# A change to a kernel

A Trainium2 kernel in raw Bass. Each change is traced through the code before it is run; then its result is given, and at the end why.

## The inputs

From the reference program:

~~~python
D_MODEL = 1024
BATCH = 1
SEQ = 256
DEPTH = 2
N_EVEN = (DEPTH + 1) // 2
N_ODD = DEPTH // 2
RMS_EPS = 1e-6
A_HEADS = 8
A_KV_HEADS = 2
A_HEAD_DIM = 64
A_WINDOW = 128
B_HEADS = 4
B_KEY_DIM = 64
B_VAL_DIM = 128
B_GATE_RANK = 16
B_GATE_TAU = 16.0
B_CHUNK = 64
C_HEADS = 8
C_HEAD_DIM = 128
C_BLOCK = 256
C_TOPK = 3
C_ROW_BLOCK = 128
REL_BUCKETS = 32
REL_MAX_DIST = 128
REL_HEADS = 8
MOE_GROUPS = 4
MOE_EXPERTS_PER_GROUP = 8
MOE_EXPERTS = MOE_GROUPS * MOE_EXPERTS_PER_GROUP
MOE_TOPK = 2
MOE_HIDDEN = 512
MOE_ROW_BLOCK = 128
EVEN_SPLITS = (A_HEADS * A_HEAD_DIM, A_KV_HEADS * A_HEAD_DIM, A_KV_HEADS * A_HEAD_DIM,
               B_HEADS * B_KEY_DIM, B_HEADS * B_KEY_DIM, B_HEADS * B_VAL_DIM,
               B_HEADS * B_VAL_DIM, B_GATE_RANK)
EVEN_IN = sum(EVEN_SPLITS)
EVEN_MIX = A_HEADS * A_HEAD_DIM + B_HEADS * B_VAL_DIM
ODD_MIX = C_HEADS * C_HEAD_DIM
DEPTH_2 = 1
NSA_HEADS = 8
NSA_KV_GROUPS = 2
NSA_HEAD_DIM = 64
CMP_LEN = 32
CMP_STRIDE = 16
def setup_inputs(seed=0):
    out = dict(first_inputs(seed))
    for name, value in second_inputs(seed + 1).items():
        if name != "x":
            out[name + "_2"] = value
    return out
def setup_inputs(seed=0):
    import zlib
    import numpy as np
    out = dict(_drawn_inputs(seed))
    spreads = {}
    factors = {'a_q_norm': 3.801,
     'a_k_norm': 2.677,
     'a_sinks': 3.364,
     'c_q_norm': 8.0,
     'c_k_norm': 5.949,
     'moe_b_group': 4.232,
     'moe_b_expert': 3.59,
     'attn_norm_2': 5.194,
     'cmp_pos_2': 28.352,
     'hg_norm_2': 32.728,
     'ffn_norm_2': 11.629,
     'b_grp_2': 9.439,
     'b_rtr_2': 35.191,
     'final_norm_2': 26.838}
    for name, (base, spread) in spreads.items():
        noise = np.random.default_rng([zlib.crc32(name.encode()), seed]).standard_normal(out[name].shape)
        drawn = base * np.exp(spread * noise) if base else spread * noise
        out[name] = jnp.asarray(drawn.astype(out[name].dtype))
    for name, factor in factors.items():
        out[name] = (out[name] * factor).astype(out[name].dtype)
    return out
~~~

## The kernel

This version passes the check below. Parts that the changes do not touch are left out, as marked.

~~~python
import math
import concourse.bass as bass
from concourse import mybir
F32 = mybir.dt.float32
I32 = mybir.dt.int32
ALU = mybir.AluOpType
ACT = mybir.ActivationFunctionType
AX = mybir.AxisListType
P = 128
TOK = 256
TILES = TOK // P
D = 1024
DC = D // P
E = 32
# ... lines 15 to 17 left out
BLOCK = 64
SEATS = BLOCK // TILES
PICKS = 2 * P
# ... lines 21 to 23 left out
CHUNK = 64
CHUNKS = TOK // CHUNK
# ... lines 26 to 29 left out
LEVELS = (32, 16, 8, 4, 2, 1)
ROPE_DIM = 16
ROPE_THETA = 500000.0
CMP_LEN, CMP_STRIDE = 32, 16
N_CMP = (TOK - CMP_LEN) // CMP_STRIDE + 1
HEADS = 8
# ... lines 36 to 54 left out
class Experts:
# ... lines 56 to 77 left out
    def load_down(self, sp, slot, u, pair):
        sp.dma_start(self.slots[slot][2].rearrange("p (half c) n -> p half c n", half=2), self.w2[u, pair]).then_inc(self.w2_landed[slot], 16)
    def load_router(self, sp):
        for dst, src in self.router:
            sp.dma_start(dst, src).then_inc(self.rt_landed, 16)
# ... lines 83 to 87 left out
def expert_stage(nc, stage, experts, x, h, hT, gate1, scale2, shift2, gate2, norm_w, consts, mem, ps, x_banks, turn_banks, following=None, store=None,
# ... lines 89 to 94 left out
    selw, sorted_x = mem["selw"], mem["sorted_x"]
    flat_hT = hT.rearrange("p c n -> p (c n)")
    xT = flat_hT.rearrange("p (t c n) -> p t c n", t=TILES, c=DC)
    sel = [flat_hT[:, t * D:t * D + PICKS] for t in range(TILES)]
# ... lines 99 to 102 left out
    xw, row = mem["xw"], norm_w.tile
    cols, halves, total, rs, floor = norm_w.cols, norm_w.halves, norm_w.total, norm_w.root, norm_w.floor
    wT, shT = cols[:, 0], cols[:, 1]
    bank_acc, bank_H, bank_T, bank_G, bank_Y = ps[0:4], ps[4], ps[5], ps[6], ps[7]
    rt_landed, w1_landed, w3_landed, w2_landed = experts.rt_landed, experts.w1_landed, experts.w3_landed, experts.w2_landed
    out_made, x_kept, squared, root_asked, root_done, root_ready, rows_ready = (
        sem(n) for n in ("out_made", "x_kept", "squared", "root_asked", "root_done", "root_ready", "rows_ready"))
# ... lines 110 to 112 left out
    sel_built, selw_built, gathered, sorted_act, sorted_dve = (sem(n) for n in ("sel_built", "selw_built", "gathered", "sorted_act", "sorted_dve"))
    starts_ready, xw_ready, first_dve = sem("starts"), sem("xw"), sem("first_dve")
# ... lines 115 to 128 left out
    picks, later = small[:, 1:3, :], [sorted_x[:, i, 0, 0:TILES * E] for i in range(2)]
    RANK, FIRST, COUNT = (bank_T[:, i * TILES * E:(i + 1) * TILES * E] for i in range(3))
    PLACE, OFFSET = bank_Y[:, 0:TILES * E], bank_T[:, 0:NR]
    HALF = FF // 2
    H1 = [bank[:, 0:HALF] for bank in (bank_H, bank_G)]
# ... lines 134 to 140 stand in the diff
        return eng.value_load(nsteps[0:1, 0:1], min_val=1, max_val=ROUNDS)
    def wait_sorted(eng, n):
        eng.wait_ge((sorted_act, sorted_dve)[n % 2], n // 2 + 1)
    def sync(sp, loads=None):
        sp.wait_ge(out_made, 4)
# ... lines 146 to 150 left out
        with sp.Fori(0, rounds) as r:
# ... lines 152 to 154 left out
            def refill_up(k, off):
                slot, u, pair, done = off % 3, off % 2, k * 3 + off // 2, r * E + k * 6 + (off - 2)
# ... lines 157 to 194 left out
        for half in range(2):
# ... lines 196 to 198 left out
    def tensor(pe):
# ... lines 200 to 221 left out
        for n, (t, c) in enumerate(GATHERS):
            if c == 0:
                pe.wait_ge(rows_ready, t + 1)
# ... lines 225 to 231 stand in the diff
                for half in range(2):
                    m = nc.tensor.matmul(out[64 * half:64 * half + 64, :], xw[:, u, c, :],
                                         w[:, c, half * HALF:(half + 1) * HALF],
                                         start=(c == 0), stop=(c == DC - 1), skip_group_check=True)
            m.then_inc(used, 1)
        def up_first(e, u, slot, nth, fresh=False):
            pe.wait_ge(xw_ready, e + 1)
# ... lines 239 to 266 left out
        def scatter(q):
# ... lines 268 to 270 left out
            for t in range(TILES):
                for half in range(2):
                    nc.tensor.matmul(bank_acc[2 * t + half][:, :], selT[:, t, :], y[:, half, :], start=False, stop=False,
                                     skip_group_check=True).then_inc(scattered[2 * t + half], 1)
# ... lines 275 to 321 left out
    def copy_y(eng_copy, u, half):
        return eng_copy(y[BLOCK * u:BLOCK * (u + 1), half, :], bank_Y[64 * half:64 * half + 64, :])
    def gate_y(u, half):
        rows = slice(64 * half, 64 * half + 64)
        return nc.vector.tensor_tensor(y[BLOCK * u:BLOCK * (u + 1), half, :], bank_Y[rows, :],
                                       gate2[rows, half * 512:half * 512 + 512], ALU.mult)
# ... lines 328 to 338 stand in the diff
            nc.scalar.activation(h[:, t, c * 512:(c + 1) * 512], x[:, t, c * 512:(c + 1) * 512], ACT.Square,
                                 accum_out=halves[:, t, c:c + 1]).then_inc(squared, 1)
# ... lines 341 to 343 left out
        def keep_turned(t):
            act.wait_ge(x_turned, 2 * t + 1)
            nc.scalar.copy(xT[:, t, 0:4, :], turn_banks[2 * t].rearrange("p (c n) -> p c n", c=4)).then_inc(xT_act, 1)
# ... lines 347 to 350 left out
        def normed(out, rows, c):
# ... lines 352 to 366 left out
        nc.scalar.activation(scalars[:, 42:44], scalars[:, 40:42], ACT.Exp).then_inc(exp_done, 1)
# ... lines 368 to 377 stand in the diff
        act.wait_ge(steps_ready, 1)
        rounds = steps(act)
        def window(u, at):
            for t in range(TILES):
                start = act.value_load(starts[0:1, t, bass.ds(at, 1)], min_val=0, max_val=PICKS)
                m = nc.scalar.copy(xw[:, u, :, t * SEATS:(t + 1) * SEATS], sorted_x[:, :, t, bass.ds(start, SEATS)])
            m.then_inc(xw_ready, 1)
        with act.Fori(0, rounds) as r:
# ... lines 386 to 390 left out
            def result(e, u):
                if gate2 is None:
                    act.wait_ge(down_done, e + 1)
                    copy_y(nc.scalar.copy, u, 0).then_inc(y_copied[0], 1)
# ... lines 395 to 461 left out
    def vector(dve):
        link = Chain(dve, dve_step)
# ... lines 464 to 520 left out
        orders = order[:, 0:E].unsqueeze(1).to_broadcast([P, TILES, E])
# ... lines 522 to 556 left out
        def normed(out, rows, c):
            if shift2 is None:
                return nc.vector.tensor_scalar(out, rows, wT[:, c:c + 1], None, ALU.mult)
# ... lines 560 to 569 stand in the diff
        full, rnd = (scalars[:, c:c + 1] for c in (20, 21))
        link(nc.vector.tensor_reduce(full, COUNT, AX.X, ALU.max))
        link(nc.vector.tensor_scalar(rnd, full, float(SEATS), 1.0, ALU.is_gt, ALU.add))
# ... lines 573 to 668 left out
def host_constants():
# ... lines 670 to 681 left out
    c["after"] = ((i[:, None] > i[None, :]) & same).astype(f)
    dist = 255 - np.arange(SKEW)
    hot = (bucket_of(dist)[None, :] == np.arange(REL_BUCKETS)[:, None])
    for name, ok in (("hot_window", (dist >= 0) & (dist < A_WINDOW)), ("hot_causal", dist >= 0)):
# ... lines 686 to 694 stand in the diff
    rope = np.concatenate([np.cos(ang), np.sin(ang)], 1).astype(f)
    c["rope"] = rope.reshape(TILES, P, ROPE_DIM).transpose(1, 0, 2).reshape(P, -1)
    c["rope_cmp"] = np.zeros((P, ROPE_DIM), f)
    c["rope_cmp"][:N_CMP] = rope[np.arange(N_CMP) * CMP_STRIDE]
# ... lines 699 to 709 left out
        self.t, self.words, self.at = nc.alloc_sbuf_tensor("arena", [P, words], F32), words, 0
# ... lines 711 to 715 left out
    def take(self, shape, parts=P):
        self.at += math.prod(shape)
        assert self.at <= self.top, (self.at, self.top)
        return self.view(shape, self.at - math.prod(shape), parts)
# ... lines 720 to 727 left out
MB = 512
# ... lines 729 to 736 left out
        return arena.take([n, DC, MB]), arena.take([n, MB], parts=1)
    def load(self, sp, slots, u, col, landed):
        cols = bass.ds(col, MB)
        sp.dma_start(slots[0][:, u], self.wv[:, :, cols]).then_inc(landed, 16)
        sp.dma_start(slots[1][:, u], self.b[:, cols]).then_inc(landed, 16)
# ... lines 742 to 752 left out
    def finisher(self, stage, blocks, banks, consts, to=None):
# ... lines 754 to 756 left out
        self.m, self.blocks, self.banks, self.consts, self.to = m, blocks, banks, consts, to
# ... lines 758 to 774 left out
        self.tile, self.landed, self.n, self.marked = tile, stage.sem("norm_w"), 0, 0
# ... lines 776 to 779 left out
    def fetch(self, sp, w_row, mark=False):
        self.n += 1
        if mark:
            self.marked = self.n
        sp.dma_start(self.tile, w_row.partition_broadcast(P)).then_inc(self.landed, 16)
    def wait(self, eng):
        eng.wait_ge(self.landed, 16 * self.n)
# ... lines 787 to 790 left out
    mark = arena.at
# ... lines 792 to 795 left out
    arena.at = misc
    part = arena.take([2, MB])
    hot, rb = arena.take([2, SKEW], parts=REL_BUCKETS + 1), arena.take([HEADS], parts=REL_BUCKETS + 1)
    crep, rows, cols = arena.take([DC, 32]), arena.take([P], parts=ROWS), arena.take([2, 3, DC])
    paired = arena.take([HEADS], parts=REL_BUCKETS + 1)
    assert arena.at <= misc + 5 * D
    arena.at = misc + 5 * D
    table = arena.take([2, SKEW], parts=HEADS)
    ss, rs = norm_sums[:, 0:TILES], norm_sums[:, TILES:2 * TILES]
    bias, weight, sums = cols[:, 0, 0:2], cols[:, 0, 2], cols[:, 1, 0:2]
# ... lines 806 to 810 left out
    masked, heads_paired, made, kept_act, kept_dve = (sem(n) for n in ("masked", "heads_paired", "made", "kept_act", "kept_dve"))
# ... lines 812 to 951 left out
    arena.at = mark
# ... lines 953 to 962 left out
    def load(self, sp, i, out):
        for a in range(P // self.COPIES):
            src = bass.AP(self.scratch.tensor, i * HEADS * self.COPIES * SKEW + P - 1 - a * self.COPIES,
                          [[SKEW - 1, self.COPIES], [self.COPIES * SKEW, HEADS], [1, TOK]])
            sp.dma_start(out[a * self.COPIES:(a + 1) * self.COPIES], src).then_inc(self.landed[i], 16)
    def wait(self, eng, i):
        eng.wait_ge(self.landed[i], 16 * P // self.COPIES)
def norm_stage(nc, tag, x, out, norm_w, scale, shift, outT=None, ident=None, banks=None, store=None,
               loads=None, ready_too=None, chunked=False):
# ... lines 972 to 1058 left out
        def out(j):
            src, w, i, m, dst = pairs[j]
            return dst[:, i:i + m, :], banks[j % 8][0:w, 0:m * TOK].rearrange("p (m n) -> p m n", m=m)
# ... lines 1062 to 1073 left out
    def __init__(self, nc, tag, w, kc, width, arena, at=None, slots=2):
# ... lines 1075 to 1078 left out
    def load(self, sp, b, u):
        src = self.w[:, bass.ds(b * self.width, self.width)]
        sp.dma_start(self.wt[:, u], src.rearrange("(c p) n -> p c n", p=P)).then_inc(self.landed[u], 16)
    def fetch(self, sp):
        for u in range(min(self.slots, self.N)):
            self.load(sp, u, u)
def project_stage(nc, columns, inT, out, arena, banks, gate=None, add=False, ahead=None, tmp=None, side=None, first=None):
    stage = columns.stage
    sem = stage.sem
    mark = arena.at
# ... lines 1089 to 1170 left out
    arena.at = mark
# ... lines 1172 to 1174 left out
    mark = arena.at
# ... lines 1176 to 1225 left out
    arena.at = mark
def head_norm_stage(nc, tag, jobs, arena, finish=None, loads=None, gated=None):
    stage = Stage(nc, tag)
    sem = stage.sem
    mark = arena.at
# ... lines 1231 to 1286 left out
    arena.at = mark
def attend_stage(nc, tag, jobs, ident, arena, psum, side=None, bias_wait=None):
    stage = Stage(nc, tag)
    sem = stage.sem
    mark = arena.at
# ... lines 1292 to 1295 left out
    L, PT = arena.take([2, G, most]), arena.take([2, 2 * G, P])
    mx, sm, es, tmp = arena.take([3, G]), arena.take([3, G]), arena.take([3, G]), arena.take([G * max(j["hd"] for j in jobs)])
# ... lines 1298 to 1300 left out
        modulation, blocks, side_slots = side
# ... lines 1302 to 1417 left out
    arena.at = mark
GLA_HEADS, GLA_K, GLA_V, GLA_RANK = 4, 64, 128, 16
HG_HEADS, HG_K, HG_V = 4, 128, 128
# ... lines 1421 to 1423 left out
    mark = arena.at
# ... lines 1425 to 1453 left out
    arena.at = mark
def gla_stage(nc, tag, g, qT, kT, k, v, out, consts, arena, psum, banks):
    stage = Stage(nc, tag)
    sem = stage.sem
    mark = arena.at
    FC = GLA_HEADS * GLA_K // P
    W = GLA_HEADS * GLA_K
    eb, ei = arena.take([FC, TOK]), arena.take([FC, TOK])
    er = arena.take([TILES, W])
    AT = arena.take([2, 4, P])
    St = arena.take([CHUNKS - 1, FC, GLA_V])
    sums, exps, decayed, attn, masked, upd, states, outs, step = (
        sem(n) for n in ("sums", "exps", "decayed", "attn", "masked", "upd", "states", "outs", "dve"))
    Bs, Rs = banks[0][:, :].rearrange("p (f n) -> p f n", f=FC), banks[1][:, :].rearrange("p (t n) -> p t n", t=TILES)
    def U(c, rows, f):
        at = (c // 2) * FC * GLA_V + f * GLA_V
# ... lines 1470 to 1477 left out
                m = nc.tensor.matmul(Rs[:, t, :], consts["after"][:, :], g[:, t, :], start=True, stop=True)
# ... lines 1479 to 1544 left out
    arena.at = mark
class Forget:
    def __init__(self, nc, stage, lb_logits, z, f, k, g, gates, arena):
        W = HG_HEADS * HG_K
# ... lines 1549 to 1566 left out
        link = Chain(dve, self.step)
# ... lines 1568 to 1581 left out
def hgrn_stage(nc, tag, g, qT, kT, k, v, out, consts, arena, banks):
    stage = Stage(nc, tag)
    sem = stage.sem
    mark = arena.at
    H, W = HG_HEADS, HG_HEADS * HG_K
    U = H * TILES
    b, eb, er = arena.take([H, TOK]), arena.take([H, TOK]), arena.take([TILES, W])
    ex, ql, kl = (arena.take([2, H * TOK]) for _ in range(3))
    A, tmp = arena.take([U, P]), arena.take([U, P])
    St, dec = arena.take([CHUNKS - 1, H, HG_V]), arena.take([H, CHUNKS])
# ... lines 1592 to 1594 left out
    flat = lambda ap: ap.rearrange("p h n -> p (h n)")
# ... lines 1596 to 1603 left out
                m = nc.tensor.matmul(banks[2 + t][:, :], consts["after"][:, :], g[:, t, :], start=True, stop=True)
# ... lines 1605 to 1712 left out
    arena.at = mark
# ... lines 1714 to 1716 left out
    mark = arena.at
    half = ROPE_DIM // 2
# ... lines 1719 to 1735 left out
    arena.at = mark
# ... lines 1737 to 1739 left out
    mark = arena.at
    hd = 64
# ... lines 1742 to 1744 left out
    kc, tmp = arena.take([2, hd], parts=N_CMP), arena.take([4, 2, ROPE_DIM // 2], parts=N_CMP)
# ... lines 1746 to 1797 left out
    arena.at = mark
IN_2 = ((512, 1024), (0, 512), (1024, 1304), (1816, 2328), (1304, 1816), (2328, 2840), (2840, 3352), (3352, 3864), (3864, 4376),
        (4376, 4888), (4888, 5400))
class Ring:
# ... lines 1802 to 1806 left out
    def tile(self, n, kc, width):
        return self.wt[n % self.SLOTS][:, 0:kc * width].rearrange("p (c n) -> p c n", c=kc)
    def load(self, sp, n):
        src = self.loads[n]
        kc, width = src.shape[0] // P, src.shape[1]
        rows = "(p c) n -> p c n" if n < self.inputs else "(c p) n -> p c n"
        sp.dma_start(self.tile(n, kc, width), src.rearrange(rows, p=P)).then_inc(self.landed[n % self.SLOTS], 16)
    def wait(self, pe, n):
        pe.wait_ge(self.landed[n % self.SLOTS], 16 * (n // self.SLOTS + 1))
class OpenNorm:
# ... lines 1817 to 1819 left out
    def fetch(self, sp, i, src):
        n = src.shape[0] // D
        sp.dma_start(self.cols[:, i:i + n], src.rearrange("(i p c) -> p i c", p=P, c=DC)).then_inc(self.landed, 16)
        self.n += 1
    def wait(self, eng, n):
        eng.wait_ge(self.landed, 16 * n)
# ... lines 1826 to 1829 left out
class Blocks:
# ... lines 1831 to 1834 left out
        for item, u in order:
            self.nth[item] = 1 + sum(v == u for v in self.slot.values())
            self.slot[item] = u
    def tile(self, item):
        width = self.sources[item].shape[2]
        return self.slots[self.slot[item]][:, 0:DC * width].rearrange("p (c n) -> p c n", c=DC)
    def load(self, sp, item):
        sp.dma_start(self.tile(item), self.sources[item]).then_inc(self.landed[self.slot[item]], 16)
    def wait(self, pe, item):
        pe.wait_ge(self.landed[self.slot[item]], 16 * self.nth[item])
def second_mixer_stage(nc, ring, done, x, h, hT, w, opening, norm_w, consts, arena, psum, banks, plan, final_norm, store):
    stage = ring.stage
    sem = stage.sem
    mark = arena.at
    ident, upto, after = consts["ident"], consts["upto"], consts["after"]
    half = ROPE_DIM // 2
    HW = HG_HEADS * HG_K
    U = HG_HEADS * TILES
    N = IN_2[-1][1]
# ... lines 1854 to 1860 stand in the diff
    oT, hgT = arena.take([4, TOK]), arena.take([HG_HEADS, TOK])
    hqT, hkT = arena.take([HG_HEADS, TOK]), arena.take([HG_HEADS, TOK])
    b, eb = (arena.view([HG_HEADS, TOK], 4 * D + i * HG_HEADS * TOK, P) for i in range(2))
    er = arena.take([TILES, HW])
    dec = arena.take([HG_HEADS, CHUNKS])
    St = arena.take([CHUNKS - 1, HG_HEADS, HG_V])
# ... lines 1867 to 1873 left out
    PAIRS = CMP_LEN // 2
# ... lines 1875 to 1878 left out
    arena.at = here
# ... lines 1880 to 1886 stand in the diff
    g = hf
# ... lines 1888 to 1892 left out
    flat = lambda ap: ap.rearrange("p h n -> p (h n)")
# ... lines 1894 to 1904 left out
    scores, scaled, maxed, probs, normed, turned, pt_copied, outs, o_kept = (
        sem(n) for n in ("scores", "scaled", "maxed", "probs", "normed", "turned", "pt_copied", "outs", "o_kept"))
# ... lines 1907 to 1916 left out
    S = psum[:, 1024:2048].rearrange("p (i n) -> p i n", i=4)
# ... lines 1918 to 1923 left out
    with nc.Block() as block:
# ... lines 1925 to 1928 left out
        serve_sync, serve_tensor, serve_scalar, serve_vector, out_made, _ = expert_stage(
# ... lines 1930 to 1953 left out
        def _(pe):
# ... lines 1955 to 2089 left out
            def compare(n):
                if n < len(LEVELS):
                    pe.wait_ge(split, n + 1)
# ... lines 2093 to 2101 stand in the diff
                project(*QUARTERS[16 + n])
            project(*QUARTERS[23])
# ... lines 2104 to 2117 stand in the diff
                pe.wait_ge(c, BLOCKS)
            for c in range(2):
# ... lines 2120 to 2129 left out
            ring.wait(pe, BRH)
# ... lines 2131 to 2146 left out
            def out(t, c):
                ring.wait(pe, OUT + c)
                pe.wait_ge(mix_copied, 2 * t + 2)
                for k in range(DC):
                    m = nc.tensor.matmul(banks[(6, 7, 0, 1)[2 * t + c]], hT[:, k, t * P:(t + 1) * P], ring.tile(OUT + c, DC, 512)[:, k, :],
                                         start=(k == 0), stop=(k == DC - 1))
                m.then_inc(out_made, 1)
# ... lines 2154 to 2259 left out
        def _(dve):
# ... lines 2261 to 2353 left out
            def scale(u):
                nk, t, s, branch = keys_of(u)
                bias = (cbias[:, t, :] if branch == 0 else causal[:, TOK - nk:]).unsqueeze(1).to_broadcast([P, 4, nk])
# ... lines 2357 to 2362 left out
            def normalise(u):
# ... lines 2364 to 2371 left out
                nc.vector.tensor_tensor(L[:, u % 2, :, 0:nk], L[:, u % 2, :, 0:nk], r.unsqueeze(2).to_broadcast([P, 4, nk]),
                                        ALU.mult).then_inc(normed, 1)
# ... lines 2374 to 2395 left out
            def factors(n):
# ... lines 2397 to 2399 left out
                nc.vector.tensor_tensor(halves(kl[:, n % 2], m)[0], halves(flat(hkT), m)[0], e0, ALU.mult)
                link(nc.vector.tensor_tensor(halves(ql[:, n % 2], m)[1], halves(flat(hqT), m)[1], e1, ALU.mult))
# ... lines 2402 to 2416 stand in the diff
                dve.wait_ge(upd, 1)
                link(nc.vector.tensor_copy(St[:, 2], update(2)))
            def carry():
                decayed_by = lambda c: dec[:, :, c:c + 1].to_broadcast([P, HG_HEADS, HG_V])
# ... lines 2421 to 2477 left out
    arena.at = mark
# ... lines 2479 to 2486 left out
def first_mixer_stage(nc, blocks, done, x, h, hT, w, mod, mods, raw_dram, raw_kept, skewed, norm_w, ccol, consts, arena, psum, banks, plan, gate2,
# ... lines 2488 to 2490 left out
    mark = arena.at
    ident, upto, after = consts["ident"], consts["upto"], consts["after"]
    N = 2320
    W, FC = GLA_HEADS * GLA_K, 2
    experts = plan[2]
    shift2, scale2, gate1 = mod[:, 3 * D:4 * D], mod[:, 4 * D:5 * D], mod[:, 2 * D:3 * D]
    oT = mod[:, 0:2 * D].rearrange("p (c n) -> p c n", c=DC)
# ... lines 2498 to 2504 left out
    arena.at = FIRST_ROWS
    pr = arena.take([TILES, N])
    g, eb, ei, er = arena.take([TILES, W]), arena.take([FC, TOK]), arena.take([FC, TOK]), arena.take([TILES, W])
    St = arena.take([CHUNKS - 1, FC, GLA_V])
    bias = arena.take([HEADS, TOK])
    qT, kT, qbT = arena.take([4, TOK]), arena.take([2, TOK]), arena.take([FC, TOK])
    PT = arena.take([2, 8, P])
    part, btile = arena.take([2, MB]), arena.take([2, 2, MB])
    assert arena.at == FIRST_HIGH
    AT = PT[:, 0].rearrange("p (two n) k -> p two n k", two=2)
# ... lines 2515 to 2517 left out
    L = h.rearrange("p t (i n) -> p t i n", i=4)
    sq = PT.rearrange("p a b k -> p (a b k)")
    qa, ka, va, qb, kb = pr[:, :, 0:512], pr[:, :, 512:640], pr[:, :, 640:768], pr[:, :, 768:1024], pr[:, :, 1024:1280]
    vb, rb, ab = pr[:, :, 1280:1792], pr[:, :, 1792:2304], pr[:, :, 2304:2320]
# ... lines 2522 to 2532 left out
    scores, scaled, maxed, probs, normed, turned, pt_copied, outs, o_kept = (
        sem(n) for n in ("scores", "scaled", "maxed", "probs", "normed", "turned", "pt_copied", "outs", "o_kept"))
    summed, kb_turned, exped, decayed, attn, upd, masked, states, gla_outs, silu_done = (
        sem(n) for n in ("summed", "kb_turned", "exped", "decayed", "attn", "upd", "masked", "states", "gla_outs", "silu"))
    o_squared, o_asked, o_root, ob_ready, ob_turned, ob_copied, step, astep = (
        sem(n) for n in ("o_squared", "o_asked", "o_root", "ob_ready", "ob_turned", "ob_copied", "dve", "act"))
# ... lines 2539 to 2551 left out
    with nc.Block() as block:
# ... lines 2553 to 2559 left out
        def _(sp):
# ... lines 2561 to 2594 left out
            for dst, src in late:
                sp.dma_start(dst, src).then_inc(late_landed, 16)
# ... lines 2597 to 2613 left out
            wait_made(sp, "M", 9)
# ... lines 2615 to 2630 stand in the diff
        def _(pe):
            def bank_free(*item):
                i = place[item]
                if i >= 2:
                    pe.wait_ge(kept[i % 2], i // 2)
            def project(n, t, part_of=None):
                lo, hi = (0, DC) if part_of is None else (part_of * 4, part_of * 4 + 4)
                width = IN_0[n][1] - IN_0[n][0]
                if lo == 0:
                    blocks.wait(pe, ("P", n))
# ... lines 2641 to 2644 left out
                if hi == DC:
                    m.then_inc(made[place["P", n, t] % 2], 1)
            def modulate(k):
                blocks.wait(pe, ("M", k))
# ... lines 2649 to 2653 left out
                m.then_inc(made[place["M", k] % 2], 1)
            def whole(k):
                wait_kept(pe, "M", k)
                bank_free("W", k)
                nc.tensor.matmul(side_bank("W", k), quads, part[:, k % 2], start=True, stop=True).then_inc(made[place["W", k] % 2], 1)
# ... lines 2659 to 2711 left out
            def output_unit(u):
# ... lines 2713 to 2718 left out
                for i in range(2):
                    for kt in range(t + 1):
                        for j in range(2):
                            m = nc.tensor.matmul(banks[6 + u % 2][64 * j:64 * j + 64, i * P:(i + 1) * P], va[:, kt, 64 * s:64 * s + 64],
                                                 PT[:, u % 2, (j * 2 + i) * (t + 1) + kt, :], start=(kt == 0 and i == 0), stop=(kt == t),
                                                 skip_group_check=True)
# ... lines 2725 to 2783 left out
            pe.wait_ge(masked, 1)
            pe.wait_ge(states, 1)
            for hd in range(GLA_HEADS):
# ... lines 2787 to 2800 stand in the diff
            modulate(8)
            whole(7)
            modulate(9)
            whole(8)
            for t in range(TILES):
                pe.wait_ge(ob_ready, t + 1)
# ... lines 2807 to 2825 stand in the diff
            serve_tensor(pe)
        @block.scalar
        def _(act):
            def keep(n, t):
                a, b = IN_0[n]
                wait_made(act, "P", n, t)
                nc.scalar.copy(pr[:, t, a:b], side_bank("P", n, t)[:, 0:b - a]).then_inc(kept[place["P", n, t] % 2], 1)
            def finish(k):
                m, j = mods[k]
                wait_made(act, "W", k)
                if k == 6:
                    skewed.wait_kept(act, 1)
# ... lines 2838 to 2841 left out
                r.then_inc(kept[place["W", k] % 2], 1)
# ... lines 2843 to 2845 left out
            for dst, src in spread:
                act.dma_start(dst, src).then_inc(spread_landed, 16)
# ... lines 2848 to 3079 left out
def middle_mixer_stage(nc, ring, done, x, h, hT, w, opening, mod, mods, skewed, norm_w, ccol, consts, arena, psum, banks, plan, gate2, following):
    stage = ring.stage
    sem = stage.sem
    mark = arena.at
    ident = consts["ident"]
    N, OUT, G = 3 * D, len(IN_1), HEADS // 2
    experts = plan[2]
    shift2, scale2, gate1 = mod[:, 3 * D:4 * D], mod[:, 4 * D:5 * D], mod[:, 2 * D:3 * D]
    oT = mod[:, 0:2 * D].rearrange("p (c n) -> p c n", c=DC)
# ... lines 3089 to 3095 left out
    bias = arena.take([HEADS, TOK])
    PT = arena.take([2, 2 * G, P])
    part, btile = arena.take([2, MB]), arena.take([2, MB])
    slots = arena.take([2, DC, MB])
    L = h.rearrange("p t (i n) -> p t i n", i=G)
# ... lines 3101 to 3105 left out
    scores, scaled, maxed, probs, normed, turned, pt_copied, outs, o_kept, step = (
        sem(n) for n in ("scores", "scaled", "maxed", "probs", "normed", "turned", "pt_copied", "outs", "o_kept", "dve"))
    serve_sync, serve_tensor, serve_scalar, serve_vector, out_made, under_way = expert_stage(
# ... lines 3109 to 3112 left out
    place = {item: i for i, item in enumerate(SIDE_1)}
# ... lines 3114 to 3116 left out
    def wait_made(eng, *item):
        eng.wait_ge(made[place[item] % 2], place[item] // 2 + 1)
    def wait_kept(eng, *item):
        eng.wait_ge(kept[place[item] % 2], place[item] // 2 + 1)
    def side_bank(*item):
        return banks[place[item] % 2]
    with nc.Block() as block:
# ... lines 3124 to 3130 left out
        def _(sp):
# ... lines 3132 to 3141 left out
            for dst, src in ((quads, w["quads"]), (wq, w["q_norm"].partition_broadcast(P)), (wk, w["k_norm"].partition_broadcast(P))):
                sp.dma_start(dst, src).then_inc(small_landed, 16)
            for item in SIDE_1:
# ... lines 3145 to 3156 stand in the diff
            for u in range(2):
                experts.load_w1(sp, u, u, 0)
# ... lines 3159 to 3165 left out
        def _(pe):
# ... lines 3167 to 3170 left out
            def project(n, t):
                ring.wait(pe, n)
# ... lines 3173 to 3176 left out
                m.then_inc(made[place["P", n, t] % 2], 1)
# ... lines 3178 to 3185 left out
            def whole(i):
# ... lines 3187 to 3224 left out
            def out(t, c, lo, hi):
                ring.wait(pe, OUT + c)
                for i in range(lo, hi):
                    m = nc.tensor.matmul(banks[2 + 2 * t + c], oT[:, i, t * P:(t + 1) * P], ring.tile(OUT + c, DC, 512)[:, i, :],
                                         start=(i == 0), stop=(i == DC - 1))
                if hi == DC:
                    m.then_inc(out_made, 1)
# ... lines 3232 to 3492 left out
def program(nc, ins, const_dram, out):
# ... lines 3494 to 3498 left out
    scratch = nc.dram_tensor("skew_scratch", (2, HEADS, SkewedBias.COPIES, SKEW), F32).ap()
    mod_scratch = nc.dram_tensor("mod_scratch", (4 * MB,), F32).ap()
    ccol = nc.alloc_sbuf_tensor("ccol", [P, DC], F32)[:, :]
    norm_tile = nc.alloc_sbuf_tensor("norm_w", [P, D], F32)[:, :]
    norm_sums = nc.alloc_sbuf_tensor("norm_sums", [P, 32], F32)[:, :]
# ... lines 3504 to 3616 left out
~~~

## The check

Each version is built for the chip and then run in the instruction-level simulator with its race detector on. The run must end, and the outputs must be finite and agree with the reference within bounds. A version can fail by a data race, a semaphore race, a deadlock, NaN or inf, wrong values, a read of memory that it has not written, or a refusal by the build. The simulator fills memory that was never written with NaN and refuses most reads of bytes that still belong to an earlier tile. The race detector takes semaphore waits and drains, with what follows from them, as order. Queue order serves between TensorE's matmuls and transposes, except in the row-tile case below; on another engine it does not order a compute instruction's write after an earlier compute instruction's read, whatever the distance. It also counts as data races, when nothing orders them, two engines on one PSUM bank and 32-partition quadrant, reads included; two matmuls from different row tiles of one tiling mode into one bank and quadrant; and two Pool instructions in which different Q7 cores both read or both write the same 16 partitions, the cores being counted from each operand's start partition. A wait on an engine's compute instruction covers its earlier compute instructions. Most reads of SBUF or PSUM bytes last written under another tensor's name are refused, padding included.

## Change 1, to the kernel above

~~~diff
--- before.py
+++ after.py
@@ -134,7 +134,8 @@
     H3 = [bank[:, HALF:FF] for bank in (bank_H, bank_G)]
     HT = bank_T[:, 0:256].rearrange("p (c n) -> p c n", c=2)
     ST = bank_T[:, 256:512].rearrange("p (t n) -> p t n", t=2)
-    XG = (bank_G, bank_H, bank_Y)
+    XG = [bank[:, 0:PICKS] for bank in (bank_G, bank_H, bank_Y)]
+    DIRECT = DC - 2
     GATHERS = [(t, c) for t in range(TILES) for c in range(DC)]
     PAIRS = E // 2
     def steps(eng):
@@ -225,7 +226,7 @@
                 pe.wait_ge(sel_built, t + 1)
             if n >= len(XG):
                 wait_sorted(pe, n - len(XG))
-            nc.tensor.matmul(XG[n % len(XG)][:, 0:PICKS], h[:, t, c * P:(c + 1) * P], sel[t], start=True, stop=True).then_inc(gathered, 1)
+            nc.tensor.matmul(XG[n % len(XG)], h[:, t, c * P:(c + 1) * P], sel[t], start=True, stop=True).then_inc(gathered, 1)
         def up(w, out, landed, used, u, slot, nth):
             pe.wait_ge(landed[slot], nth * 16)
             for c in range(DC):
@@ -328,11 +329,14 @@
     def finished(b, rounds, eng, eng_copy):
         eng.wait_ge(scattered[b], rounds * PAIRS)
         eng_copy(x[:, b // 2, (b % 2) * 512:(b % 2) * 512 + 512], bank_acc[b][:, :])
-    def spread(n, eng_copy, place):
+    def first_columns(n, place):
         t, c = GATHERS[n]
-        rows = XG[n % len(XG)]
-        m = place(xw[:, 0, c, t * SEATS:(t + 1) * SEATS], rows[:, 0:SEATS], c)
-        return m, place(sorted_x[:, c, t, 0:PICKS], rows[:, 0:PICKS], c)
+        return place(xw[:, 0, c, t * SEATS:(t + 1) * SEATS], XG[n % len(XG)][:, 0:SEATS], c)
+    def all_columns(n, place):
+        t, c = GATHERS[n]
+        return place(sorted_x[:, c, t, 0:PICKS], XG[n % len(XG)], c)
+    def first_window(eng_copy, t, chunks):
+        return eng_copy(xw[:, 0, 0:chunks, t * SEATS:(t + 1) * SEATS], sorted_x[:, 0:chunks, t, 0:SEATS])
     def scalar(act):
         def square(t, c):
             act.wait_ge(x_kept, 2 * t + c + 1)
@@ -368,10 +372,13 @@
         nc.scalar.preload_act_table(ACT.Silu)
         for n in range(0, len(GATHERS), 2):
             act.wait_ge(gathered, n + 1)
-            m, whole = spread(n, nc.scalar.copy, normed)
             if n == len(GATHERS) - 2:
-                m.then_inc(xw_ready, 1)
-            whole.then_inc(sorted_act, 1)
+                first_columns(n, normed).then_inc(xw_ready, 1)
+            all_columns(n, normed).then_inc(sorted_act, 1)
+            if n == DC + 2:
+                act.wait_ge(sorted_act, DC // 2)
+                act.wait_ge(sorted_dve, DC // 2)
+                first_window(nc.scalar.copy, 0, DC)
         act.wait_ge(sorted_act, len(GATHERS) // 2)
         act.wait_ge(sorted_dve, len(GATHERS) // 2)
         act.wait_ge(starts_ready, 1)
@@ -560,10 +567,13 @@
             return nc.vector.tensor_scalar(out, rows, wT[:, c:c + 1], shT[:, c:c + 1], ALU.mult, ALU.add)
         def keep_sorted(n):
             dve.wait_ge(gathered, n + 1)
-            m, whole = spread(n, nc.vector.tensor_copy, normed)
             if n == len(GATHERS) - 1:
-                m.then_inc(first_dve, 1)
-            whole.then_inc(sorted_dve, 1)
+                first_columns(n, normed).then_inc(first_dve, 1)
+            all_columns(n, normed).then_inc(sorted_dve, 1)
+            if n == len(GATHERS) - 3:
+                dve.wait_ge(sorted_act, n // 2 + 1)
+                dve.wait_ge(sorted_dve, n // 2 + 1)
+                first_window(nc.vector.tensor_copy, 1, DIRECT)
         keep_sorted(1)
         keep_sorted(3)
         dve.wait_ge(counted, 1)
@@ -686,9 +696,9 @@
         c[name] = np.concatenate([hot & ok, ~ok[None]], 0).astype(f)
     j = np.arange(TOK)
     c["causal"] = np.where(P + i[:, None] - j[None, :] >= 0, 0.0, -BIG).astype(f)
-    c["levels"] = np.stack([((i[:, None] // (2 * m)) == (i[None, :] // (2 * m))) & (i[:, None] % (2 * m) < m)
-                            & (i[None, :] % (2 * m) >= m) for m in LEVELS] + [i[:, None] == i[None, :]], 1
-                           ).astype(f).reshape(P, -1)
+    key, query = np.arange(P)[:, None] % CHUNK, np.arange(CHUNK)[None, :]
+    c["levels"] = np.stack([((key // (2 * m)) == (query // (2 * m))) & (key % (2 * m) < m) & (query % (2 * m) >= m) for m in LEVELS]
+                           + [key == query], 1).astype(f).reshape(P, -1)
     half = ROPE_DIM // 2
     inv = (f(ROPE_THETA) ** (-np.arange(half, dtype=f) / f(half))).astype(f)
     ang = np.arange(TOK, dtype=f)[:, None] * inv[None, :]
@@ -1854,7 +1864,7 @@
     BLOCKS = len(IN_2)
     BRN, BRH, OUT = BLOCKS, BLOCKS + 1, BLOCKS + 2
     pr = arena.take([TILES, N])
-    levels, causal = arena.take([896]), arena.take([TOK])
+    levels, causal = arena.take([(len(LEVELS) + 1) * CHUNK]), arena.take([TOK])
     qT, ksT, kwT = arena.take([4, TOK]), arena.take([2, TOK]), arena.take([2, TOK])
     kcT, vc = arena.take([2, 16]), arena.take([2, 64], parts=N_CMP)
     kd = arena.take([TILES, 2, 2, 64])
@@ -1880,7 +1890,8 @@
     ex, ql, kl = (arena.take([2, HG_HEADS * TOK]) for _ in range(3))
     PT = arena.take([2, 8, P])
     L = h.rearrange("p t (i n) -> p t i n", i=4)
-    A, tmp = PT[:, 0], PT[:, 1]
+    A, masked = (PT[:, 0].rearrange("p n k -> p (n k)")[:, i * U * CHUNK:(i + 1) * U * CHUNK].rearrange("p (u k) -> p u k", u=U) for i in range(2))
+    tmp = PT[:, 1]
     mixed = h
     kv = pr[:, :, 512:1280].rearrange("p t (s g d) -> p t s g d", s=6, g=2)
     hk, hf, hq, hi, hg = pr[:, :, 0:HW], pr[:, :, 1816:2328], pr[:, :, 1304:1816], pr[:, :, 2328:2840], pr[:, :, 2840:3352]
@@ -2093,9 +2104,12 @@
                 if n >= 2:
                     pe.wait_ge(added_up, n - 1)
                 for u in range(U):
-                    s = slice(u * P, (u + 1) * P)
-                    kk, qq = (kl[:, n % 2, s], ql[:, n % 2, s]) if n < len(LEVELS) else (flat(hkT)[:, s], flat(hqT)[:, s])
-                    m = nc.tensor.matmul(banks[2 + 2 * (n % 2) + u // 4][:, (u % 4) * P:(u % 4 + 1) * P], kk, qq, start=True, stop=True)
+                    for part in range(2):
+                        at = u * P + part * CHUNK
+                        s = slice(at, at + CHUNK)
+                        kk, qq = (kl[:, n % 2, s], ql[:, n % 2, s]) if n < len(LEVELS) else (flat(hkT)[:, s], flat(hqT)[:, s])
+                        m = nc.tensor.matmul(banks[2 + 2 * (n % 2)][part * CHUNK:(part + 1) * CHUNK, u * CHUNK:(u + 1) * CHUNK], kk, qq,
+                                             start=True, stop=True, skip_group_check=True)
                 m.then_inc(level, 1)
             for n in range(len(LEVELS) + 1):
                 compare(n)
@@ -2104,14 +2118,16 @@
             pe.wait_ge(ready, 1)
             for t in range(TILES):
                 for hd in range(HG_HEADS):
-                    o = banks[6 + t][:, hd * HG_V:(hd + 1) * HG_V]
-                    m = nc.tensor.matmul(o, A[:, hd * TILES + t, :], hi[:, t, hd * HG_V:(hd + 1) * HG_V], start=True, stop=False,
-                                         skip_group_check=True)
+                    for c in (2 * t, 2 * t + 1):
+                        part = slice(64 * (c % 2), 64 * (c % 2) + 64)
+                        nc.tensor.matmul(banks[6 + t][part, hd * HG_V:(hd + 1) * HG_V], A[part, hd * TILES + t, :],
+                                         hi[part, t, hd * HG_V:(hd + 1) * HG_V], start=(hd == 0), stop=(c == 0), skip_group_check=True)
+                for hd in range(HG_HEADS):
                     for c in (2 * t, 2 * t + 1):
                         if c:
                             part = slice(64 * (c % 2), 64 * (c % 2) + 64)
-                            m = nc.tensor.matmul(o[part, :], eb[:, hd, c * CHUNK:(c + 1) * CHUNK], St[:, c - 1, hd, :],
-                                                 start=False, stop=True, skip_group_check=True)
+                            m = nc.tensor.matmul(banks[6 + t][part, hd * HG_V:(hd + 1) * HG_V], eb[:, hd, c * CHUNK:(c + 1) * CHUNK],
+                                                 St[:, c - 1, hd, :], start=False, stop=True, skip_group_check=True)
                 m.then_inc(hg_outs, 1)
             ring.wait(pe, BRN)
             for c in kept:
@@ -2402,15 +2418,11 @@
                 dve.sem_inc(split, 1)
             def collect(n):
                 dve.wait_ge(level, n + 1)
-                mask = levels[:, n * P:(n + 1) * P].unsqueeze(1).to_broadcast([P, 4, P])
-                dst = tmp if n else A
-                for i in range(2):
-                    r = nc.vector.tensor_tensor(dst[:, 4 * i:4 * i + 4, :],
-                                                banks[2 + 2 * (n % 2) + i].rearrange("p (u k) -> p u k", u=4), mask, ALU.mult)
-                link(r)
+                mask = levels[:, n * CHUNK:(n + 1) * CHUNK].unsqueeze(1).to_broadcast([P, U, CHUNK])
+                link(nc.vector.tensor_tensor(masked if n else A, banks[2 + 2 * (n % 2)].rearrange("p (u k) -> p u k", u=U), mask, ALU.mult))
                 dve.sem_inc(added_up, 1)
                 if n:
-                    link(nc.vector.tensor_tensor(A, A, tmp, ALU.add))
+                    link(nc.vector.tensor_tensor(A, A, masked, ALU.add))
             def update(c):
                 return banks[(6, 7, 5)[c]].rearrange("p (h v) -> p h v", h=HG_HEADS)
             def free_last_update():
@@ -2615,16 +2627,17 @@
             experts.load_w1(sp, 1, 1, 0)
             wait_made(sp, "M", 10)
             experts.load_w1(sp, 0, 0, 0)
+            sp.wait_ge(ob_copied, 2)
+            experts.load_router(sp)
+            for u in range(2):
+                experts.load_down(sp, u, u, 0)
             for item in (("M", 10), ("M", 11), ("W", 11)):
                 wait_kept(sp, *item)
             for i in range(2):
                 sp.dma_start(raw_dram.unsqueeze(0)[:, i * 2 * MB:(i + 1) * 2 * MB], raw[i]).then_inc(raw_kept, 16)
-            experts.load_router(sp)
             sp.wait_ge(raw_kept, 32)
-            sp.wait_ge(ob_copied, 2)
             for u in range(2):
                 experts.load_w3(sp, u, u, 0)
-                experts.load_down(sp, u, u, 0)
             open_cols(sp)
             serve_sync(sp)
         @block.tensor
@@ -2787,14 +2800,15 @@
                 rows = slice(64 * (hd % 2), 64 * (hd % 2) + 64)
                 for t in range(TILES):
                     n = (hd // 2) * TILES + t
-                    o = banks[6 + hd % 2][:, n * P:(n + 1) * P]
-                    m = nc.tensor.matmul(o, AT[:, hd % 2, n, :], vb[:, t, hd * GLA_V:(hd + 1) * GLA_V], start=True, stop=False,
-                                         skip_group_check=True)
-                    for c in (2 * t, 2 * t + 1):
-                        if c:
-                            half = slice(64 * (c % 2), 64 * (c % 2) + 64)
-                            m = nc.tensor.matmul(o[half, :], eb[rows, hd // 2, c * CHUNK:(c + 1) * CHUNK], St[rows, c - 1, hd // 2, :],
-                                                 start=False, stop=True, skip_group_check=True)
+                    nc.tensor.matmul(banks[6 + hd % 2][:, n * P:(n + 1) * P], AT[:, hd % 2, n, :], vb[:, t, hd * GLA_V:(hd + 1) * GLA_V],
+                                     start=(n == 0), stop=False, skip_group_check=True)
+            for pair in range(GLA_HEADS // 2):
+                for c in range(1, CHUNKS):
+                    for q in range(2):
+                        rows, half = slice(64 * q, 64 * q + 64), slice(64 * (c % 2), 64 * (c % 2) + 64)
+                        n = pair * TILES + c // 2
+                        m = nc.tensor.matmul(banks[6 + q][half, n * P:(n + 1) * P], eb[rows, pair, c * CHUNK:(c + 1) * CHUNK],
+                                             St[rows, c - 1, pair, :], start=False, stop=True, skip_group_check=True)
             m.then_inc(gla_outs, 1)
             modulate(7)
             whole(6)
@@ -2807,19 +2821,22 @@
                 for c in range(4):
                     m = nc.tensor.transpose(banks[2 + t][:, c * P:(c + 1) * P], ob[:, t, c * P:(c + 1) * P], ident[:, :])
                 m.then_inc(ob_turned, 1)
+            def out(t, c):
+                pe.wait_ge(ob_copied, t + 1)
+                blocks.wait(pe, ("O", c))
+                for k in range(DC):
+                    m = nc.tensor.matmul(banks[4 + 2 * t + c], oT[:, k, t * P:(t + 1) * P], blocks.tile(("O", c))[:, k, :],
+                                         start=(k == 0), stop=(k == DC - 1))
+                m.then_inc(out_made, 1)
+            out(0, 0)
             modulate(10)
             whole(9)
             modulate(11)
             whole(10)
+            out(0, 1)
             whole(11)
-            for t in range(TILES):
-                pe.wait_ge(ob_copied, t + 1)
-                for c in range(2):
-                    blocks.wait(pe, ("O", c))
-                    for k in range(DC):
-                        m = nc.tensor.matmul(banks[4 + 2 * t + c], oT[:, k, t * P:(t + 1) * P], blocks.tile(("O", c))[:, k, :],
-                                             start=(k == 0), stop=(k == DC - 1))
-                    m.then_inc(out_made, 1)
+            out(1, 0)
+            out(1, 1)
             wait_kept(pe, "W", 10)
             wait_kept(pe, "W", 11)
             pe.wait_ge(late_landed, 16 * len(late))
@@ -3145,12 +3162,13 @@
                 if item[0] == "P" and item[2] == 1 and item[1] + ring.SLOTS < len(ring.loads):
                     wait_made(sp, *item)
                     ring.load(sp, item[1] + ring.SLOTS)
-                if item == ("P", 0, 1):
-                    skewed.load(sp, 1, bias)
-                    norm_w.fetch(sp, w["norm2"], mark=True)
                 if item[0] == "M" and item[1] + 2 < len(mods):
                     wait_kept(sp, *item)
                     load_mod(item[1] + 2)
+                if item == ("M", 1):
+                    skewed.load(sp, 1, bias)
+                if item == ("M", 2):
+                    norm_w.fetch(sp, w["norm2"], mark=True)
             wait_kept(sp, "M", 6)
             wait_kept(sp, "M", 7)
             experts.load_router(sp)
~~~

### Trace

1. The hunks, in the diff's order.
- `XG` becomes three `[P, 256]` views of bank_G, bank_H and bank_Y. `DIRECT = 6` is new, and the gather matmul takes `XG[n % 3]`.
- `spread` splits into `first_columns`, `all_columns` and `first_window`. The ScalarE and VectorE loops then write `xw[:, 0]` at fewer points, with new waits on `sorted_act` and `sorted_dve`.
- The host constant `levels` goes from 7*128 to 7*64 columns, and its tile from 896 to 448 words.
- Second mixer: `A` and `masked` are halves of `PT[:, 0]`. `compare` uses banks 2 and 4 only, in 64x64 blocks. The first output matmuls on banks 6 and 7 use K=64, and the multiply in `collect` is one instruction.
- First mixer, SP: the router and `load_down` move ahead of the `kept` and `raw_kept` waits.
- First mixer, PE: the GLA output matmuls are regrouped on banks 6 and 7, and the output projections are spread around `modulate(10)` to `whole(11)`.
- Middle mixer: the bias load moves to ("M", 1) and the norm fetch to ("M", 2).

2. Gather coverage of `xw[:, 0]`. GATHERS has 16 entries, n = 8t + c; ScalarE takes even n and VectorE odd n.
- For t=0, ScalarE at n = 10 copies chunks 0..7. It waits `sorted_act >= 4` (n = 0, 2, 4, 6) and `sorted_dve >= 4` (n = 1, 3, 5, 7), which are all eight t=0 pieces.
- For t=1, VectorE at n = 13 copies chunks 0..5, that is n = 8..13. It waits `sorted_act >= 13 // 2 + 1 = 7` (n = 0..12 even) and `sorted_dve >= 7` (n = 1..13 odd).
- Chunks 6 and 7 come from `first_columns` at n = 14 and n = 15.
Every element has a writer, and each read of `sorted_x` follows a semaphore, the reading engine's own writes included.

3. Can the new waits block? Gather n waits on sorted n-3, so gather 10 already implies that VectorE has kept n = 7. VectorE at 13 needs ScalarE's n = 12, which needs gather 12, which needs VectorE's n = 9. No cycle appears. `xw_ready` comes from ScalarE's n = 14 instruction, after its window copy. `first_dve` comes from n = 15, after VectorE's window copy. A wait on an engine's compute instruction covers its earlier compute instructions, so both windows are published. `all_columns` still increments eight times on each side, so the later waits for 8 hold.

4. Are the values the same? The old code applied `normed` to the first SEATS columns directly. The new code copies `sorted_x` columns 0:32, which are already normed. They are equal. The copies are SBUF to SBUF on ScalarE and VectorE and legal.

5. `levels`. `key` is [128,1] modulo 64 and `query` is [1,64]. Each mask broadcasts to [128,64], and the stack reshapes to [128,448] = 7*64, the size of the new tile. The old masks never left a 64-chunk, since the largest 2m is 64, so nothing is lost. The load itself is left out, and so are the fixed addresses that later tiles might meet after the 448-word shift. The tiles only move down, so space shrinks.

6. `compare`. U = 8. For u = 0 part 0, `at` = 0, out is bank 2 rows 0:64, columns 0:64. For u = 3 part 1, `at` = 448, out is rows 64:128, columns 192:256. For u = 7 part 1, `at` = 960, columns 448:512. The eight 64-column blocks fill 512 fp32 exactly, one bank. K is 128 for all of them, so there is one row tile with column tiles at 0 and 64. Each matmul is complete on its own, so `start=True` clearing has-written bits in its quadrants hurts no partial sum. Reuse at n >= 2 waits `added_up >= n - 1`, and `collect` increments that after its linked read. Every partition and column of the bank is written before the read.

7. `collect`. `PT[:, 0]` is 1024 words, and `A` takes 0:512 and `masked` 512:1024, each as [P, 8, 64]. They do not overlap. The multiply has one PSUM input and one SBUF input, as VectorE allows. The add into `A` is linked after the multiply, and the next multiply follows the linked add. The old `A` covered all of `PT[:, 0]`, so whatever wait admitted its first write admits both halves.

8. Second-mixer outputs. `A[part, hd*2+t, :]` is [64 keys, 64 queries] and `hi[part, t, ...]` is [64, 128], both starting at partition 0 or 64. The index u = hd*2 + t matches `flat(...)` at hd*256 + t*128. Does `start=(hd == 0)` lose anything? At hd = 0, c even clears quadrants 0 and 1 of the bank, and c odd clears 2 and 3. hd = 1..3 write disjoint columns with clear bits and so overwrite. The inter-chunk matmuls then find their bits set and add. The Trainium skill's PSUM page gives exactly this idiom: the starting flag only on the first matmul there, with later groups on disjoint columns.

9. Row tiles in step 8. Row tile 0 writes only quadrants 0 and 1, and row tile 64 only 2 and 3, so two tiles of the 64-row mode never share a bank and quadrant. The later K=128 matmuls are another mode and cover the same array rows. That closes the conflict the checker names.

10. First-mixer GLA outputs. n = 0..3 in each of banks 6 and 7, with start only at n = 0. Those matmuls are M=128, so one start clears all four quadrants and n = 1..3 overwrite. The second loop has c = 1, 2, 3 mapping to n = 2*pair + 0, 1, 1 and halves 1, 0, 1, as before. q = 0 writes bank 6 from row tile 0 and q = 1 writes bank 7 from row tile 64. No bank sees both row tiles. The last matmul carries `gla_outs`, and matmuls complete in program order.

11. Output projection order. `out(0,0)` uses bank 4, `out(0,1)` bank 5, then 6 and 7, so `out_made` counts stand for the same banks. The side banks are 0 and 1 and the transposes use 2 and 3. The new hazard is that PE now waits `ob_copied >= 1` before `modulate(10)`. If the copying engine waited for M10 or W9 first, this would be a cycle. That engine's order is left out. On the SP side, no block load appears after `wait_made(sp, "M", 9)`, so blocks ("O", 0), M10 and M11 are already requested when PE gets there.

12. SP reorder. Router and down loads now follow `ob_copied >= 2` but not the keeping of M10, M11, W11 or `raw_kept`. Old code let the down load run while the output matmuls still read the O blocks, so it does not cover those. Whether slot part 2 or the router tiles cover M11's block or `raw` depends on left-out address lines. The w3 loads keep all their waits. Nothing printed shows an overlap.

13. Middle mixer. `load_mod(item[1] + 2)` and `wait_kept(sp, "M", 6)` imply that M1 and M2 are in SIDE_1, so both loads are issued once. `marked` is set while the SP block is traced, as before. A hang needs M1 to be kept only after the first use of the bias. SIDE_1 is not printed.

14. Weighing. The arithmetic, has-written bits, row tiles and semaphore counts close on printed lines. The riskiest accesses are the K=64 matmuls into banks 6 and 7, closed by `start=(hd == 0)` with disjoint quadrants per row tile. What remains open is a hang from `out(0,0)` or the bias load, or a race from the early down and router loads, and each rests on unprinted lines. No fault follows from the printed code, so the forecast is a pass with moderate reserve.

Verdict before the run: it passes the check (chance of passing: 72 in 100).

### Result

The version passed the check. It also gave the right result on a Trainium2 chip.

## Why change 1 passed

A near version failed with a data race:

~~~text
PsumBankConflict: PSUM bank conflict (core 0): Activation READ(psum) and the earlier PE WRITE(psum) both use PSUM bank 6, partitions 0-31, and nothing orders them: the earlier instruction is PE instruction #482 and engine Activation is only synchronized with PE instructions through #479.
Prior Instruction I-1074 :  PE Matmult out=[dt.float32@psum_set+3328:[[4096, 128], [1, 256]]] in=[dt.float32@hT_set:[[2048, 128], [1, 256]], dt.float32@h_set+384:[[2048, 128], [1, 128]]] start_tensor_calc=True stop_tensor_calc=True tile_size=(128, 128) tile_position=(0, 0)  update:S[l0_moe_gathered]++1
[cut]
~~~

From that version to this one (the hunks that bear on the fault; 10 others are left out):

~~~diff
--- before.py
+++ after.py
@@ -135,5 +135,5 @@
     HT = bank_T[:, 0:256].rearrange("p (c n) -> p c n", c=2)
     ST = bank_T[:, 256:512].rearrange("p (t n) -> p t n", t=2)
-    XG = [bank[:, i * PICKS:(i + 1) * PICKS] for i in range(2) for bank in (bank_G, bank_H, bank_Y)]
+    XG = [bank[:, 0:PICKS] for bank in (bank_G, bank_H, bank_Y)]
     DIRECT = DC - 2
     GATHERS = [(t, c) for t in range(TILES) for c in range(DC)]
~~~

The easiest break is PSUM reuse in the gathers. `XG` is three views, one per bank (`bank_G`, `bank_H`, `bank_Y`), so `n % len(XG)` returns to bank_G at n = 3. There `if n >= len(XG): wait_sorted(pe, n - len(XG))` makes TensorE wait for `sorted_act >= 1`, the end of ScalarE's read of gather 0.

The near version made six half-bank views, so `len(XG)` was 6 and gather 3 waited for nothing of gather 0. The message matches: the write at `psum_set+3328` is 6*512 + 256, the second half of bank 6 (`ps[6]`, bank_G), and `h_set+384` is t = 0, c = 3, so n = 3. ScalarE takes even n. It was synchronized through #479, three before #482, which is likely gather 0. Its read is then likely of gather 0's columns.

Disjoint columns do not help: the Trainium skill's PSUM page makes bank and 32-partition quadrant the unit of collision, and the message says the same.

VectorE's window copy holds by `dve.wait_ge(sorted_act, n // 2 + 1)` and its twin: at n = 13 both counts are 7. ScalarE's holds by its two waits for `DC // 2`, which is 4. The K=64 matmuls hold because each row tile keeps its own quadrants in the second mixer and its own bank in the first.

The trace in hindsight. The forecast was right. Step 3 comes nearest, with "Gather n waits on sorted n-3", but uses it only against deadlock. No step asks whether a gather's write meets a read in the same bank, and step 14 names banks 6 and 7 of the K=64 outputs as riskiest instead. Step 11's side banks and its block requests, step 12's slot and `raw` addresses, step 13's `SIDE_1` order and step 5's moved addresses rested on left-out lines. The pass settles, for the simulator, the doubts about `out(0, 0)`, the early down and router loads, and the bias load. The correct chip result agrees, but does not prove each order.

To carry over. When PSUM buffers rotate between a TensorE writer and other readers, check that the reuse wait counts banks, not column slices: two slices in one bank and 32-partition quadrant need an order between the read of one and the write of the other.
